# A change to a kernel

A Trainium2 kernel in raw Bass. Each change is traced through the code before it is run; then its result is given, and at the end why.

## The inputs

From the reference program:

~~~python
D_MODEL = 1024
BATCH = 1
SEQ = 256
DEPTH = 2
CHUNK = 64
Q_BLOCK = 128
NORM_EPS = 1e-6
DA_HEADS = 4
DA_DK = 64
DA_DV = 2 * DA_DK
HG_HEADS = 4
HG_DK = 128
HG_DV = 128
ML_HEADS = 4
ML_DK = 128
ML_DV = 128
ML_CONV = 4
N_BRANCH = 3
BRANCH_W = 512
D_FF = 2816
N_EXPERTS = 8
TOP_K = 2
N_DENSE = (DEPTH + 1) // 2
N_MOE = DEPTH // 2
A_QK = DA_HEADS * DA_DK
COLS = (('a_q1', A_QK), ('a_q2', A_QK), ('a_k1', A_QK), ('a_k2', A_QK),
        ('a_v', DA_HEADS * DA_DV),
        ('b_q', HG_HEADS * HG_DK), ('b_f', HG_HEADS * HG_DK),
        ('b_i', HG_HEADS * HG_DV), ('b_g', HG_HEADS * HG_DV),
        ('c_qk', 2 * ML_HEADS * ML_DK), ('c_v', ML_HEADS * ML_DV),
        ('c_o', ML_HEADS * ML_DV), ('c_i', ML_HEADS), ('c_f', ML_HEADS),
        ('gate', N_BRANCH * D_MODEL))
COL_NAMES = tuple(n for n, _ in COLS)
COL_OFFSETS = tuple(int(v) for v in np.cumsum([s for _, s in COLS])[:-1])
D_IN = sum(s for _, s in COLS)
HEAD_DIM = 64
BLOCK = 128
def setup_inputs(seed=0):
    out = dict(first_inputs(seed))
    for name, value in second_inputs(seed + 1).items():
        if name != "x":
            out[name + "_2"] = value
    return out
def setup_inputs(seed=0):
    import zlib
    import numpy as np
    out = dict(_drawn_inputs(seed))
    spreads = {}
    factors = {'norm1_w': 4.677,
     'norm2_w': 2.999,
     'c_conv_b': 6.889,
     'a_qnorm_w': 8.0,
     'a_knorm_w': 7.431,
     'a_lambda_q1': 4.753,
     'a_lambda_k1': 4.701,
     'a_lambda_q2': 5.926,
     'a_lambda_k2': 5.13,
     'a_subln_w': 8.0,
     'b_lb_logits': 3.675,
     'b_gnorm_w': 8.0,
     'c_igate_b': 64.0,
     'c_norm_w': 8.0,
     'moe_router_b': 6.972,
     'norm_g_2': 8.0,
     'fox_q_norm_2': 8.0,
     'fox_k_norm_2': 8.0,
     'dsw_q_norm_2': 8.0,
     'dsw_k_norm_2': 8.0}
    for name, (base, spread) in spreads.items():
        noise = np.random.default_rng([zlib.crc32(name.encode()), seed]).standard_normal(out[name].shape)
        drawn = base * np.exp(spread * noise) if base else spread * noise
        out[name] = __import__('jax').numpy.asarray(drawn.astype(out[name].dtype))
    for name, factor in factors.items():
        out[name] = (out[name] * factor).astype(out[name].dtype)
    return out
~~~

## The kernel

This version passes the check below. Parts that the changes do not touch are left out, as marked.

~~~python
import math
from contextlib import ExitStack, contextmanager
import numpy as np
import concourse.bass as bass
from concourse import mybir
F32 = mybir.dt.float32
I32 = mybir.dt.int32
ACT = mybir.ActivationFunctionType
ALU = mybir.AluOpType
X = mybir.AxisListType.X
P = 128
D = 1024
KC = D // P
T = 2
S = T * P
DEPTH = 2
UNIT = 2048
UC = UNIT // KC
RING = 11
RING_MIX = 7
D_FF = 2816
FG = D_FF // UC
NE = 8
EXPERT_UNITS = 3 * FG
EPS = 1e-6
NEG = -1e30
HEADS = 4
# ... lines 28 to 31 left out
QUADS = 4
# ... lines 33 to 47 left out
for _name, _n in [("c", KC), ("bmod", 2 * 48), ("n1", 2 * KC), ("n2", 2 * KC), ("router", KC * NE),
# ... lines 49 to 51 left out
    COLS[_name] = (sum(n for _, n in COLS.values()), _n)
N_COLS = sum(n for _, n in COLS.values())
ROWS = {}
# ... lines 55 to 69 stand in the diff
    after = [("fox", 0, j) for j in range(4 * QUADS)] + [("foxo", 0, j) for j in range(4)]
    after += [("dsw", 0, j) for j in range((3 * DG + 1) * QUADS)] + [("dswo", 0, j) for j in range(4)]
    return before, experts, after
def ring_plan():
# ... lines 74 to 88 stand in the diff
    def __init__(self, sem):
        self.sem, self.n, self.turn = sem, 0, 0
    def more(self, n=1):
        self.n += n
        return self.sem, self.n + self.turn
    def at(self, n):
        return self.sem, n + self.turn
@contextmanager
def turns(eng, times, per):
    with eng.Fori(0, times) as i:
# ... lines 99 to 102 left out
        for c, n in per.items():
            assert c.n - start[c] == n, (c.sem, c.n - start[c], n)
            c.turn, c.n = 0, start[c] + n * times
# ... lines 106 to 111 stand in the diff
            return ctx.enter_context(nc.sbuf_tensor(name, list(shape), dt))
        def sem(name):
            return ctx.enter_context(nc.semaphore(name))
        ring = sb("ring", P, RING, UNIT)
        W = ring[:, RING_MIX:RING, :].rearrange("p a b -> p (a b)")
        x = sb("x_rows", P, T, D)
        hT = sb("hT", P, KC, S)
        RW = 2560
        RA = sb("RA", P, T, RW)
        RB = sb("RB", P, T, RW)
        YT = sb("YT", P, 3, HEADS, S)
        QT2 = sb("QT2", P, 3072)
        gates_row = sb("gates_row", P, 2, D)
        colt = sb("colt", P, N_COLS)
        rowt = sb("rowt", P, N_ROWS)
        ident = sb("ident", P, P)
        ones = sb("ones", P, P)
        tri = sb("tri", P, P)
        causal = sb("causal", P, S)
        causalT = sb("causalT", P, P)
        dist = sb("dist", P, S)
        lev = sb("lev", P, len(LEVELS), P)
# ... lines 134 to 147 stand in the diff
        sinr = sb("sinr", P, T, ROT)
        posi = sb("posi", P, T, dt=I32)
        idx = sb("idx", P, S, dt=I32)
        idx2 = sb("idx2", P, S, dt=I32)
        iotaf = sb("iotaf", P, P)
        most = sb("most", P, 1, dt=I32)
        negS = small[:, 192:200]
        sumS = small[:, 200:208]
        recS = small[:, 208:216]
# ... lines 157 to 162 stand in the diff
            return colt[:, o:o + n]
        def row(name):
            o, n = ROWS[name]
            return rowt[:, o:o + n]
        landed = [sem(f"landed{s}") for s in range(RING)]
        unit_done = sem("unit_done")
        burst_for_dve = sem("burst_for_dve")
        burst_for_act = sem("burst_for_act")
        dve_took = sem("dve_took")
        act_took = sem("act_took")
        dve_gave_pe = sem("dve_gave_pe")
        act_gave_pe = sem("act_gave_pe")
        dve_gave_act = sem("dve_gave_act")
        act_gave_dve = sem("act_gave_dve")
        dve_step = sem("dve_step")
# ... lines 178 to 188 stand in the diff
        stages = ["mix0", "ffn0", "mix1", "moe", "fox", "dsw"]
        last = stages.index(stop) if stop else len(stages) - 1
        gain = {unit_done: EXPERT_UNITS, burst_for_act: FG + 1, burst_for_dve: 4,
                act_took: 2 * FG + 1, dve_took: FG + 5, dve_gave_pe: 2, dve_step: 12}
        full = {}
        def bank_of(eng, key, turn=None):
            bank, s, v = full[key]
            eng.wait_ge(s, v if turn is None else turn * gain[s] + v)
            return bank
        A_QT = W[:, 0:2048].rearrange("p (b s) -> p b s", b=8)
        A_SQ = W[:, 2048:3072]
        COND = W[:, 3072:4096].rearrange("p (k n) -> p k n", k=KC)
# ... lines 201 to 230 left out
        moe_sum = RB[:, :, 1024:2048]
# ... lines 232 to 241 left out
        ATT = [(t, h) for t in range(T) for h in range(4)]
        block = ctx.enter_context(nc.Block())
        @block.tensor
        def _(pe):
# ... lines 246 to 248 left out
            from_dve, from_act = Count(dve_gave_pe), Count(act_gave_pe)
            freed = {}
            state = {"unit": 0, "U": 0, "T": 0, "S": 0}
            def free(bank):
                if bank in freed:
                    c, n = freed[bank]
                    pe.wait_ge(*c.at(n))
# ... lines 256 to 261 left out
            def need(key):
                who, n = ticket[key]
                pe.wait_ge(*took[who].at(n))
            def next_bank(kind):
                banks = {"U": [0, 1], "T": [2, 3], "S": [4, 6]}[kind]
                b = banks[state[kind] % 2]
                state[kind] += 1
                free(b)
                if kind == "S":
                    free(b + 1)
                return b
            def landed_unit(turn=None, base_fill=None):
                u = state["unit"]
                state["unit"] += 1
                s, fill, _ = plan[u]
                if turn is None:
                    pe.wait_ge(landed[s], 16 * fill)
# ... lines 279 to 284 stand in the diff
                b = next_bank("U")
                for t in range(tiles):
                    for k in range(KC):
                        m = pe.matmul(ps[:, b, t * UC:(t + 1) * UC], lhs[:, k, t * P:(t + 1) * P],
                                      ring[:, s, k * UC:(k + 1) * UC], start=k == 0, stop=k == KC - 1)
                m.then_inc(unit_done, 1)
                unit_full(who, [b], key)
# ... lines 292 to 295 left out
            def finish(m, who, banks, key):
                c, sem_ = (for_dve, burst_for_dve) if who == "dve" else (for_act, burst_for_act)
                c.more()
                m.then_inc(sem_, 1)
                full[key] = (banks[0], sem_, c.n)
                taken_by(who, banks, key)
# ... lines 302 to 306 left out
            def norm_T(tag, src):
                for t in range(T):
                    pe.wait_ge(*from_dve.more())
                    for g in range(2):
# ... lines 311 to 316 stand in the diff
                    b = next_bank("U")
                    for k in range(KC):
                        m = pe.matmul(ps[:, b, 0:UC], COND[:, k, :], ring[:, s, k * UC:(k + 1) * UC],
                                      start=k == 0, stop=k == KC - 1)
                    m.then_inc(unit_done, 1)
                    unit_full("dve", [b], ("mod", l, j))
            def diff_attention(l):
                QT = A_QT
                for t in range(T):
                    pe.wait_ge(*from_dve.more())
# ... lines 327 to 330 left out
                for t in range(T):
                    nk = (t + 1) * P
                    def score(h):
# ... lines 334 to 339 left out
                        finish(m, "dve", [b], ("aS", l, t, h))
                    score(0)
                    bo = 5 + 2 * t
# ... lines 343 to 350 stand in the diff
                        need(("aA", l, t, h))
                        if h == 0:
# ... lines 353 to 358 left out
            def y_T(l, br):
                for t in range(T):
                    pe.wait_ge(*from_dve.more())
                    transposes("dve", ("yT", l, br, t), [(Y_A, Y_B, Y_C)[br][:, t, i, :] for i in range(4)])
            def hgrn(l):
                Qb, Kb, Qp, Kp, att, attx = B_Q, B_K, B_QP, B_KP, B_ATT, B_ATTX
                for i in range(2):
                    for t in range(T):
# ... lines 367 to 372 stand in the diff
                        rows_unit("act", ("c", l, n + 1))
                    else:
                        gates(l, range(0, 1))
                    pe.wait_ge(*from_dve.more())
                    q, k = (Qb, Kb) if n == 0 else (Qp, Kp)
                    for t in range(T):
                        b = next_bank("S")
                        for h in range(HEADS):
# ... lines 381 to 384 left out
                pe.wait_ge(*from_dve.more())
# ... lines 386 to 411 left out
            def mlstm(l):
# ... lines 413 to 433 left out
                for h in range(HEADS):
                    b = next_bank("S")
# ... lines 436 to 441 stand in the diff
                    vv = lambda t_: RA[:, t_, 1024 + h * CV:1024 + (h + 1) * CV]
                    b = next_bank("T")
# ... lines 444 to 447 left out
            def merge(l, br):
                need(("yT", l, br, T - 1))
                for j in range(2):
# ... lines 451 to 456 left out
                    m.then_inc(unit_done, 1)
                    unit_full("dve", [b, b + 1], ("branch", l, br, j))
            def project(tag, src_ready):
                for t in range(T):
                    pe.wait_ge(*from_dve.more())
                    for g in range(2):
                        transposes("act", (tag, t, g), [src_ready(t, 4 * g + i) for i in range(4)])
                need((tag, T - 1, 1))
# ... lines 465 to 479 stand in the diff
                y_T(l, 1)
                mlstm(l)
                merge(l, 0)
                gates(l, range(8, 12))
# ... lines 484 to 489 stand in the diff
                for g in range(2):
                    b = next_bank("T")
# ... lines 492 to 507 left out
            def swiglu(l, turn=None):
                tiles = T if turn is None else 1
                def down(g):
# ... lines 511 to 520 left out
                    m.then_inc(unit_done, 1)
# ... lines 522 to 527 left out
                for g in range(FG):
# ... lines 529 to 532 left out
                    if turn is not None and g == 2:
                        pe.wait_ge(*from_dve.more())
                        transposes("act", ("spread", l), [pick_w[:, t, :] for t in range(T)])
                    if turn is not None and g == FG - 1:
# ... lines 537 to 542 stand in the diff
                    taken_by("dve", [4 + 2 * t, 5 + 2 * t], ("y", l, t))
                if turn is not None:
                    scatter(l)
            def ffn(l):
# ... lines 547 to 556 left out
                pe.wait_ge(*from_dve.more())
# ... lines 558 to 567 left out
                pe.wait_ge(unit_done, done.n)
                pe.wait_ge(most_known, 1)
                more = pe.value_load(most[0:1, 0:1], min_val=0, max_val=S)
                before = {c: c.n for c in (done, for_act, for_dve)}
                with pe.If(more > P):
                    experts(2)
                with pe.Else():
                    for c, n in before.items():
                        pe.sem_inc(c.sem, c.n - n)
            def all_taken():
                for c in took.values():
                    pe.wait_ge(c.sem, c.n)
                freed.clear()
            def experts(l):
# ... lines 582 to 587 left out
                with turns(pe, NE, {c: gain[c.sem] for c in
# ... lines 589 to 630 left out
            def fox():
# ... lines 632 to 640 left out
                pe.wait_ge(*from_dve.more())
# ... lines 642 to 647 left out
                def turn_rows(qd):
                    QA = F_QA
                    pe.wait_ge(*from_dve.more())
# ... lines 651 to 662 left out
            def dsw():
# ... lines 664 to 666 left out
                def turn_rows(qd):
                    rows = (RA, RB)[qd % 2]
                    pe.wait_ge(*from_dve.more())
# ... lines 670 to 695 left out
            state["end"] = state["unit"]
            ticket["units"] = state["unit"]
        @block.sync
# ... lines 699 to 706 stand in the diff
            units = ticket["units"]
            def kind(u):
                return 0 if u is None else 2 if u >= n_before else 1
# ... lines 710 to 717 stand in the diff
            while u < min(units, n_before):
                load(u)
                u += 1
            def expert_loads(base):
                for k in range(RING):
                    load(base + k, n_before + k)
# ... lines 724 to 730 stand in the diff
                for k in range((NE - 1) * EXPERT_UNITS + RING, n_experts):
                    load(base + k, n_before + k)
            if units > n_before:
                expert_loads(n_before)
                for s in range(RING):
                    sp.wait_ge(landed[s], 16 * max(f for s_, f, _ in plan[:n_before + n_experts] if s_ == s))
                sp.wait_ge(most_known, 1)
# ... lines 738 to 740 left out
                with sp.Else():
                    for s in range(RING):
                        sp.sem_inc(landed[s], 16 * (n_experts // RING))
                for u in range(n_before + 2 * n_experts, units):
                    load(u, u - n_experts)
            for t in range(T):
                sp.wait_ge(out_ready, 1)
                sp.dma_start(out_d[t * P:(t + 1) * P, :], x[:, t, :]).then_inc(out_written, 16)
            sp.wait_ge(out_written, 16 * T)
        @block.gpsimd
        def _(pool):
            n = [0]
            def link(ins):
                n[0] += 1
                ins.then_inc(pool_step, 1)
                pool.wait_ge(pool_step, n[0])
            link(pool.memset(ones[:, :], 1.0))
            link(pool.memset(ident[:, :], 0.0))
            link(pool.affine_select(out=ident[:, :], in_=ident[:, :], compare_op=ALU.not_equal, fill=1.0,
                                    base=0, pattern=[[-1, P]], channel_multiplier=1))
            link(pool.affine_select(out=tri[:, :], in_=ones[:, :], compare_op=ALU.is_ge, fill=0.0,
                                    base=0, pattern=[[1, P]], channel_multiplier=-1))
            link(pool.memset(causal[:, :], 0.0))
            link(pool.affine_select(out=causal[:, P:S], in_=causal[:, P:S], compare_op=ALU.is_ge, fill=NEG,
                                    base=0, pattern=[[-1, P]], channel_multiplier=1))
            link(pool.memset(causalT[:, :], 0.0))
            link(pool.affine_select(out=causalT[:, :], in_=causalT[:, :], compare_op=ALU.is_ge, fill=NEG,
                                    base=0, pattern=[[1, P]], channel_multiplier=-1))
            link(pool.memset(sel[:, :, :], 0.0))
            link(pool.affine_select(out=sel[:, :, :], in_=sel[:, :, :], compare_op=ALU.not_equal, fill=1.0,
                                    base=0, pattern=[[-1, HEADS], [0, P]], channel_multiplier=1))
# ... lines 772 to 774 left out
            link(pool.affine_select(out=dist[:, P:S], in_=dist[:, P:S], compare_op=ALU.is_ge, fill=0.0,
                                    base=0, pattern=[[-1, P]], channel_multiplier=1))
            link(pool.affine_select(out=dmask[:, 0, 0:P], in_=dmask[:, 0, 0:P], compare_op=ALU.is_ge, fill=0.0,
                                    base=0, pattern=[[1, P]], channel_multiplier=-1))
            link(pool.tensor_tensor(dist[:, P:S], dist[:, P:S], dmask[:, 0, 0:P], ALU.add))
            link(pool.affine_select(out=dist[:, P + 64:S], in_=dist[:, P + 64:S], compare_op=ALU.is_ge,
                                    fill=-NEG, base=-64, pattern=[[0, 64]], channel_multiplier=1))
# ... lines 782 to 791 left out
            pool.memset(junk[:, :], 0.0).then_inc(masks_made, 1)
        @block.scalar
        def _(act):
            step, took = Count(act_step), Count(act_took)
            gave_pe, gave_dve = Count(act_gave_pe), Count(act_gave_dve)
            from_dve = Count(dve_gave_act)
            def link(ins, c=step):
                ins.then_inc(c.sem, 1)
                act.wait_ge(*c.more())
            def fn(out, in_, func, **kw):
                return nc.scalar.activation(out, in_, func, **kw)
            def taken(key):
                who, n = ticket[key]
                act.wait_ge({"dve": dve_took, "act": act_took}[who], n)
            def rows_out(key, dst, func=ACT.Copy, turn=None):
                b = bank_of(act, key, turn)
                tiles = dst.shape[1]
                link(fn(dst, ps[:, b, 0:tiles * UC].rearrange("p (t c) -> p t c", t=tiles), func), took)
# ... lines 810 to 812 left out
            def root(a):
                act.wait_ge(*from_dve.more())
                link(fn(a, a, ACT.Sqrt), gave_dve)
            def norm_T(first=False):
                if not first:
                    act.wait_ge(*from_dve.more())
                for t in range(T):
                    link(fn(RB[:, t, 0:D], x[:, t, :], ACT.Square, accum_out=ssx[:, t:t + 1]), gave_dve)
                root(ssx)
# ... lines 822 to 828 left out
            def constants():
                act.wait_ge(*from_dve.more())
                link(fn(lamt[:, 0:4], small[:, 0:4], ACT.Exp), gave_dve)
                act.wait_ge(*from_dve.more())
                link(fn(lbc[:, 2, :], lbc[:, 3, :], ACT.Sigmoid, scale=-1.0))
                softplus_of_minus_abs(lbc[:, 4, :], lbc[:, 3, :], gave_dve)
                act.wait_ge(*from_dve.more())
                link(fn(sinr[:, :, :], sinr[:, :, :], ACT.Sin))
                link(fn(cosr[:, :, :], cosr[:, :, :], ACT.Sin), gave_dve)
            def diff_attention(l):
                root(meansq[:, 0:32])
                for t in range(T):
                    nk = (t + 1) * P
                    for h in range(HEADS):
                        act.wait_ge(*from_dve.more())
                        link(fn(A_E[:, 0:nk], A_S[:, 0:nk], ACT.Exp, bias=negS[:, 0:1],
# ... lines 845 to 850 stand in the diff
                if j < 4:
                    rows_out(("c", l, j), RA[:, :, j * UC:(j + 1) * UC])
# ... lines 853 to 864 left out
            def hgrn(l):
# ... lines 866 to 870 left out
                if l > 0:
                    act.wait_ge(*from_dve.more())
# ... lines 873 to 875 left out
                for i in range(len(LEVELS)):
                    act.wait_ge(*from_dve.more())
# ... lines 878 to 883 left out
                act.wait_ge(*from_dve.more())
# ... lines 885 to 892 left out
            def mlstm(l):
# ... lines 894 to 899 left out
                act.wait_ge(*from_dve.more())
                link(fn(C_EM4, C_EM4, ACT.Exp, scale=-1.0), gave_pe)
                act.wait_ge(*from_dve.more())
                link(fn(C_QK, C_QK, ACT.Silu), gave_pe)
                for h in range(HEADS):
                    act.wait_ge(*from_dve.more())
# ... lines 906 to 917 left out
            def mixer(l):
                norm_T(first=l == 0)
                for j in range(6):
# ... lines 921 to 929 stand in the diff
                project(f"m{l}")
            def swiglu(l, turn=None):
                tiles = T if turn is None else 1
# ... lines 933 to 936 left out
                    rows_out(("w1", l, g), gate_h[:, g % 2, 0:tiles * UC].rearrange("p (t c) -> p t c", t=tiles),
                             ACT.Silu, turn)
# ... lines 939 to 943 left out
            def ffn(l):
# ... lines 945 to 948 left out
                act.wait_ge(*from_dve.more())
                link(fn(comb[:, :, :], comb[:, :, :], ACT.Exp), gave_dve)
                def experts(l):
# ... lines 952 to 956 left out
                before = took.n
                with act.If(more > P):
                    experts(2)
                with act.Else():
                    act.sem_inc(act_took, took.n - before)
# ... lines 962 to 966 left out
            def attention(groups, tag, qd, name, units, turned):
                def exps(n):
                    t, _ = ATT[n]
                    act.wait_ge(*from_dve.more())
# ... lines 971 to 1015 left out
            mixer(0)
# ... lines 1017 to 1025 stand in the diff
            if want("fox"):
                fox()
            if want("dsw"):
                dsw()
        @block.vector
        def _(dve):
# ... lines 1032 to 1037 stand in the diff
                dve.wait_ge(*c.more())
            def taken(key, turn=None):
                _, n = ticket[key]
                dve.wait_ge(act_took, n if turn is None else turn * gain[act_took] + n)
            def tt(out, a, b, op, c=step):
                link(v.tensor_tensor(out, a, b, op), c)
            def ts(out, a, s1, s2, op0, op1=None, c=step):
                if op1 is None:
                    link(v.tensor_scalar(out, a, s1, None, op0), c)
                else:
                    link(v.tensor_scalar(out, a, s1, s2, op0, op1), c)
            def stt(out, a, s_, b, op0, op1, c=step):
                link(v.scalar_tensor_tensor(out, a, s_, b, op0, op1), c)
# ... lines 1051 to 1063 left out
            def norm_T(tag, scale, shift, between=None):
                for t in range(T):
                    dve.wait_ge(*from_act.more())
                inverse_root(ssx, D)
                for t in range(T):
                    ts(RB[:, t, 0:D], x[:, t, :], ssx[:, t:t + 1], None, ALU.mult, c=gave_pe)
                if between:
                    between()
                for t in range(T):
                    for g in range(2):
                        b = bank_of(dve, (tag, t, g))
                        for i in range(4):
                            k = 4 * g + i
                            o, src = hT[:, k, t * P:(t + 1) * P], ps[:, b, i * P:(i + 1) * P]
                            c = took if i == 3 else step
                            if shift is None:
                                ts(o, src, scale[:, k:k + 1], None, ALU.mult, c=c)
                            else:
                                ts(o, src, scale[:, k:k + 1], shift[:, k:k + 1], ALU.mult, ALU.add, c=c)
            def constants():
# ... lines 1084 to 1124 left out
                ts(w, cosr[:, :, :], math.pi, -two_pi, ALU.is_gt, ALU.mult)
                tt(cosr[:, :, :], cosr[:, :, :], w, ALU.add)
                ts(cosr[:, :, :], cosr[:, :, :], 3.1415925, -3.1415925, ALU.min, ALU.max)
# ... lines 1128 to 1148 stand in the diff
                for t in range(T):
                    square_sums(meansq[:, 4 * t:4 * t + 4], Y[:, t, :, :].rearrange("p h d -> p (h d)"),
                                sq[:, 0:512], HEADS, HD)
# ... lines 1152 to 1162 left out
            def diff_attention(l):
# ... lines 1164 to 1177 left out
                for t in range(T):
                    nk = (t + 1) * P
                    for h in range(HEADS):
# ... lines 1181 to 1186 left out
                        link(v.reciprocal(recS[:, 0:2], sumS[:, 0:2]))
                        tt(recS[:, 1:2], recS[:, 1:2], lamt[:, 4 + l:5 + l], ALU.mult)
# ... lines 1189 to 1201 stand in the diff
                if l > 0:
                    for h in range(HEADS):
                        ts(B_QP[:, h, :], B_E[:, h, :], lbc[:, 3, h:h + 1], None, ALU.subtract)
# ... lines 1205 to 1248 left out
            def mlstm(l):
# ... lines 1250 to 1275 left out
                for h in range(HEADS):
                    stt(C_G[:, 0:P], C_M[:, h, 0:P], -1.0, causalT[:, :], ALU.mult, ALU.add)
# ... lines 1278 to 1283 stand in the diff
                    o = ps[:, b, :].rearrange("p (t c) -> p t c", t=T)
                    den = small[:, 272:274]
# ... lines 1286 to 1311 left out
            def add_rows(tag, gate=None):
                tmp = RB[:, :, 2048:2304]
                for j in range(4):
                    b = bank_of(dve, (tag, j))
                    if gate is None:
                        link(v.tensor_copy(tmp, view(b, T, UC)), took)
                    else:
                        g = gate[:, j * UC:(j + 1) * UC].unsqueeze(1).broadcast_to([P, T, UC])
                        tt(tmp, view(b, T, UC), g, ALU.mult, c=took)
                    o = x[:, :, j * UC:(j + 1) * UC]
                    tt(o, o, tmp, ALU.add, c=gave_act if j == 3 else step)
            def mixer(l):
# ... lines 1324 to 1336 stand in the diff
                hgrn(l)
                mlstm(l)
                merge(l, 0)
                y_T(l, 2, col("cnorm", l))
# ... lines 1341 to 1347 stand in the diff
                    taken(("w1", l, g), turn)
                    b = bank_of(dve, ("w3", l, g), turn)
                    tt(hid[:, g % 2, 0:tiles, :], view(b, tiles, UC),
# ... lines 1351 to 1356 stand in the diff
                       c=gave_pe if t else step)
            def picked(l, name, turn=None):
                for g in range(2):
# ... lines 1360 to 1367 stand in the diff
                link(v.tensor_copy(w9[:, :, 0:NE], w_all))
                link(v.memset(w9[:, :, NE:NE + 1], 0.0))
                picks(0)
                picked(l, "pick0")
                with turns(dve, NE, {c: gain[c.sem] for c in (took, step, gave_pe)}) as i:
# ... lines 1373 to 1383 left out
                    for t in range(T):
                        b = bank_of(dve, ("back", l, t), i)
# ... lines 1386 to 1400 stand in the diff
                lg = ps[:, b, 0:T * NE].rearrange("p (t e) -> p t e", t=T)
                tt(comb[:, :, :], lg, row("rb").unsqueeze(1).broadcast_to([P, T, NE]), ALU.add, c=took)
# ... lines 1403 to 1431 left out
                before = {c: c.n for c in (took, step, gave_pe)}
                with dve.If(more > P):
                    experts(2)
                with dve.Else():
# ... lines 1436 to 1442 stand in the diff
                dve.wait_ge(*from_act.more())
                def score(n):
# ... lines 1445 to 1563 left out
            v.memset(junk[:, 0:1], 0.0).then_inc(out_ready, 1)
# ... lines 1565 to 1569 left out
def lay_out(inp):
    before, experts, after = stream_plan()
# ... lines 1572 to 1574 left out
    starts = {n: [c for lo, hi in spans for c in range(lo, hi, UC)]
              for n, spans in (("a", W_IN_A), ("b", W_IN_B), ("c", W_IN_C))}
# ... lines 1577 to 1583 stand in the diff
        elif name == "gate":
            stream[u] = unit_of(w_in[l], W_IN_GATE + j * UC)
        elif name == "branch":
# ... lines 1587 to 1602 left out
    def put(name, a, lo=0):
# ... lines 1604 to 1642 left out
~~~

## The check

Each version is built for the chip and then run in the instruction-level simulator with its race detector on. The run must end, and the outputs must be finite and agree with the reference within bounds. A version can fail by a data race, a semaphore race, a deadlock, NaN or inf, wrong values, a read of memory that it has not written, or a refusal by the build. The simulator fills memory that was never written with NaN and refuses most reads of bytes that still belong to an earlier tile.

## Change 1, to the kernel above

~~~diff
--- before.py
+++ after.py
@@ -55,15 +55,22 @@
 for _name, _n in [("lam", 2 * 4 * AK), ("rb", NE), ("foxbf", 16), ("dswg", 2 * DG * 64)]:
     ROWS[_name] = (sum(n for _, n in ROWS.values()), _n)
 N_ROWS = sum(n for _, n in ROWS.values())
+FFN_PARTS = [([(0, j) for j in range(20, 24)] + [(1, j) for j in range(24)])[(3 * g + 1) * (g > 0):3 * g + 4]
+             for g in range(FG - 1)]
 def stream_plan():
     def mixer(l):
-        parts = [("mod", 0, 8), ("a", 0, 6), ("b", 0, 8), ("mod", 8, 24), ("c", 0, 8), ("gate", 0, 8),
-                 ("branch", 0, 2), ("gate", 8, 12), ("branch", 2, 6), ("out", 0, 4)]
-        return [(name, l, j) for name, lo, hi in parts for j in range(lo, hi)]
+        first = [("mod", l, j) for j in range(8)] if l == 0 else []
+        pairs = [(name, l, j + o) for j in range(8) for name, o in (("b", 0), ("part", 8))[:2 - l]]
+        parts = [("gate", 0, 6), ("part", 16, 17), ("gate", 6, 7), ("part", 17, 18), ("gate", 7, 8),
+                 ("part", 18, 20), ("branch", 0, 2), ("gate", 8, 12), ("branch", 2, 6), ("out", 0, 4)]
+        return (first + [("a", l, j) for j in range(6)] + pairs + [("c", l, j) for j in range(8)]
+                + [(name, l, j) for name, lo, hi in parts for j in range(lo, hi) if name != "part" or l == 0])
     def ffn(name, e):
         u = [("w1" + name, e, 0), ("w3" + name, e, 0)]
         for g in range(1, FG):
             u += [("w1" + name, e, g), ("w3" + name, e, g), ("w2" + name, e, g - 1)]
+            if name == "f":
+                u += [("part", *p) for p in FFN_PARTS[g - 1]]
         return u + [("w2" + name, e, FG - 1)]
     before = mixer(0) + ffn("f", 0) + mixer(1)
     experts = [u for e in range(NE) for u in ffn("m", e)]
@@ -74,15 +81,18 @@
     before, experts, after = stream_plan()
     experts = experts * 2
     fills, last, out = [0] * RING, [None] * RING, []
-    at = 0
-    for name, _, _ in before + experts + after:
-        n = RING if name[:2] in ("w1", "w2", "w3") else RING_MIX
+    at, freed = 0, {"part": 0, "": 0}
+    for name, l, j in before + experts + after:
+        in_ffn = name[:2] in ("w1", "w2", "w3") or (name == "part" and (l == 1 or j >= 20))
+        n = RING if in_ffn else RING_MIX
         if out and n != kind:
             at = 0
         kind, s = n, at % n
         fills[s] += 1
         out.append((s, fills[s], last[s]))
-        last[s] = len(out) - 1
+        who = name if name in freed else ""
+        freed[who] += 1
+        last[s] = (len(out) - 1, who, freed[who])
         at += 1
     return out
 class Count:
@@ -106,6 +116,12 @@
 def two_blocks(nc, stream, cols_d, rows_d, bgate_d, x_d, pos_d, out_d, stop=None):
     n_before, n_experts, n_after = (len(u) for u in stream_plan())
     plan = ring_plan()
+    names = stream_plan()[0]
+    part_units = {(l, j): u for u, (name, l, j) in enumerate(names) if name == "part"}
+    n_parts = len(part_units)
+    parts_order = list(dict.fromkeys((l, j // 4) for l, j in part_units))
+    parts_at = {p: n for n, p in enumerate(parts_order)}
+    parts_by = {g: [(l, j // 4) for l, j in (FFN_PARTS[g - 2] if g >= 2 else []) if j % 4 == 3] for g in range(FG)}
     ctx = ExitStack()
     with ctx:
         def sb(name, *shape, dt=F32):
@@ -134,14 +150,15 @@
         dmask = sb("dmask", P, DG, S)
         sel = sb("sel", HEADS, HEADS, P)
         cond = sb("cond", P, KC)
-        modc = sb("modc", P, 48)
-        A1 = sb("A1", P, KC)
-        A2 = sb("A2", P, KC)
+        modc_l = [sb(f"modc{l}", P, 48) for l in range(DEPTH)]
+        A1_l = [sb(f"A1{l}", P, KC) for l in range(DEPTH)]
+        A2_l = [sb(f"A2{l}", P, KC) for l in range(DEPTH)]
         junk = sb("junk", P, P)
         small = sb("small", P, 512)
         lamt = sb("lamt", P, 8)
         lbc = sb("lbc", P, 6, HEADS)
         qc66 = sb("qc66", P, 2)
+        part_sum = sb("part_sum", P, 4 * UC)
         aT_sb = sb("aT_sb", P, 2, P)
         comb = sb("comb", P, T, NE)
         cosr = sb("cosr", P, T, ROT)
@@ -157,6 +174,8 @@
         meansq = small[:, 128:176]
         ssx = small[:, 448:450]
         ps = ctx.enter_context(nc.psum_tensor("ps", [P, 8, 512], F32))
+        PART = [part_sum[:, :], QT2[:, 2048:3072]]
+        gates_l = [gates_row[:, :, :], QT2[:, 0:2048].rearrange("p (a b) -> p a b", a=2)]
         psS = [ps[:, 4:6, :].rearrange("p a b -> p (a b)"), ps[:, 6:8, :].rearrange("p a b -> p (a b)")]
         def col(name, lo=0, n=1):
             o = COLS[name][0] + lo
@@ -178,11 +197,11 @@
         act_step = sem("act_step")
         pool_step = sem("pool_step")
         most_known = sem("most_known")
+        part_done = sem("part_done")
         masks_made = sem("masks_made")
         inputs_in = sem("inputs_in")
         bgate_in = sem("bgate_in")
         work_free = sem("work_free")
-        gates_free = sem("gates_free")
         out_ready = sem("out_ready")
         out_written = sem("out_written")
         ticket = {}
@@ -279,6 +298,8 @@
                 else:
                     pe.wait_ge(landed[s], turn * (16 * 3) + 16 * fill)
                 return s
+            def skip_unit():
+                state["unit"] += 1
             def rows_unit(who, key, turn=None, tiles=T, lhs=None):
                 lhs = hT if lhs is None else lhs
                 s = landed_unit(turn)
@@ -311,6 +332,21 @@
                         transposes("dve", (tag, t, g),
                                    [src[:, t, (4 * g + i) * P:(4 * g + i + 1) * P] for i in range(4)])
                 need((tag, T - 1, 1))
+            def mod_spread(l, part):
+                pe.wait_ge(part_done, 4 * parts_at[l, part] + 4)
+                acc = PART[parts_at[l, part] % 2]
+                if part in (2, 5):
+                    for i in range(2):
+                        b = next_bank("T")
+                        m = pe.matmul(ps[:, b, :], ones[:, :], acc[:, 512 * i:512 * (i + 1)],
+                                      start=True, stop=True)
+                        finish(m, "dve", [b], ("modp", l, part, i))
+                else:
+                    b = next_bank("T")
+                    for i in range(8):
+                        m = pe.matmul(ps[:, b, i:i + 1], acc[:, i * P:(i + 1) * P], ones[:, 0:1],
+                                      start=True, stop=True)
+                    finish(m, "dve", [b], ("modp", l, part, 0))
             def mod(l, units):
                 for j in units:
                     s = landed_unit()
@@ -343,8 +379,12 @@
                     for h in range(HEADS):
                         if h + 1 < HEADS:
                             score(h + 1)
-                        n = 8 + 2 * (HEADS * t + h)
-                        mod(l, range(n, n + 2))
+                        n = HEADS * t + h
+                        rows_unit("act", ("b", l, n))
+                        if l == 0:
+                            skip_unit()
+                        if l == 0 and n == 5:
+                            mod_spread(0, 2)
                         pe.wait_ge(*from_dve.more())
                         a = A_W[:, h % 2, :]
                         transposes("act", ("aA", l, t, h), [a[:, i * P:(i + 1) * P] for i in range(t + 1)])
@@ -367,6 +407,8 @@
                         transposes("act", ("bT", l, i, t),
                                    [RB[:, t, 512 * i + j * P:512 * i + (j + 1) * P] for j in range(4)])
                 y_T(l, 0)
+                if l == 0:
+                    mod_spread(0, 3)
                 rows_unit("act", ("c", l, 0))
                 for n in range(len(LEVELS) + 1):
                     if n + 1 < C_UNITS:
@@ -436,6 +478,8 @@
                     pe.matmul(ps[:, b, 0:S], QK[:, 4 + h, 0:P], QK[:, h, :], start=True, stop=True)
                     m = pe.matmul(ps[:, b, S:S + P], QK[:, 4 + h, P:S], QK[:, h, P:S], start=True, stop=True)
                     finish(m, "dve", [b, b + 1], ("cw", l, h))
+                    if l == 0:
+                        skip_unit()
                     gates(l, range(min(6 + h, C_UNITS), min(7 + h, C_UNITS)))
                     need(("cw", l, h))
                     Wt = C_W
@@ -465,15 +509,13 @@
                 for j in range(4):
                     rows_unit("dve", (tag + "o", j))
             def mixer(l):
-                pe.wait_ge(*from_dve.more())
-                mod(l, range(8))
                 if l == 0:
+                    pe.wait_ge(*from_dve.more())
+                    mod(l, range(8))
                     pe.wait_ge(masks_made, 1)
                 norm_T(f"n1{l}", RB)
                 for j in range(6):
                     rows_unit("act", ("a", l, j))
-                for j in range(8):
-                    rows_unit("act", ("b", l, j))
                 diff_attention(l)
                 hgrn(l)
                 gates(l, range(2, 3))
@@ -484,6 +526,8 @@
                 y_T(l, 2)
                 merge(l, 1)
                 merge(l, 2)
+                if l == 0:
+                    mod_spread(0, 4)
                 project(f"m{l}", lambda t, i: RA[:, t, i * P:(i + 1) * P])
             def gather(l, first):
                 pe.wait_ge(*from_dve.more())
@@ -537,6 +581,11 @@
                         gather(l, False)
                     if g >= 1:
                         down(g - 1)
+                    if turn is None and g >= 1:
+                        for _ in FFN_PARTS[g - 1]:
+                            skip_unit()
+                        for part in parts_by[g]:
+                            mod_spread(*part)
                 turn_rows(FG - 1)
                 down(FG - 1)
                 for t in range(tiles):
@@ -699,8 +748,9 @@
         def _(sp):
             sp.dma_start(colt[:, :], cols_d).then_inc(inputs_in, 16)
             sp.dma_start(rowt[:, :], rows_d.broadcast_to([P, N_ROWS])).then_inc(inputs_in, 16)
-            sp.dma_start(gates_row[:, :, :].rearrange("p a b -> p (a b)"),
-                         bgate_d[0:1, :].broadcast_to([P, 2 * D])).then_inc(bgate_in, 16)
+            for l in range(DEPTH):
+                sp.dma_start(gates_l[l].rearrange("p a b -> p (a b)"),
+                             bgate_d[l:l + 1, :].broadcast_to([P, 2 * D])).then_inc(bgate_in, 16)
             sp.dma_start(posi[:, :], pos_d).then_inc(inputs_in, 16)
             for t in range(T):
                 sp.dma_start(x[:, t, :], x_d[t * P:(t + 1) * P, :]).then_inc(inputs_in, 16)
@@ -710,8 +760,8 @@
             def load(u, at=None):
                 s, _, prev = plan[u]
                 if prev is not None:
-                    sp.wait_ge(unit_done, prev + 1)
-                if s >= RING_MIX and kind(u) != kind(prev):
+                    sp.wait_ge(part_done if prev[1] else unit_done, prev[2])
+                if s >= RING_MIX and kind(u) != kind(prev and prev[0]):
                     sp.wait_ge(work_free, kind(u))
                 sp.dma_start(ring[:, s, :], stream[u if at is None else at, :, :]).then_inc(landed[s], 16)
             u = 0
@@ -724,7 +774,7 @@
                 with sp.Fori(0, NE - 1) as i:
                     for k in range(EXPERT_UNITS):
                         s = plan[base + RING + k][0]
-                        sp.wait_ge(unit_done, i * EXPERT_UNITS + (base + k + 1))
+                        sp.wait_ge(unit_done, i * EXPERT_UNITS + (base - n_parts + k + 1))
                         sp.dma_start(ring[:, s, :],
                                      stream[bass.ds(i * EXPERT_UNITS + (n_before + RING + k), 1), :, :]
                                      .squeeze(0)).then_inc(landed[s], 16)
@@ -845,6 +895,9 @@
                                 accum_out=sumS[:, 0:1]))
                         link(fn(A_E[:, nk:2 * nk], A_S[:, nk:2 * nk], ACT.Exp, bias=negS[:, 1:2],
                                 accum_out=sumS[:, 1:2]), gave_dve)
+                        n = HEADS * t + h
+                        rows_out(("b", l, n), RB[:, :, n * UC:(n + 1) * UC],
+                                 ACT.Silu if n in (2, 3, 6, 7) else ACT.Copy)
                         blocks_out(("aA", l, t, h), aT_sb[:, 0:t + 1, :], t + 1)
                 root(meansq[:, 0:8])
             def c_rows(l, j):
@@ -921,9 +974,6 @@
                     if l == 0 and j == 2:
                         constants()
                     rows_out(("a", l, j), RA[:, :, j * UC:(j + 1) * UC])
-                for j in range(8):
-                    rows_out(("b", l, j), RB[:, :, j * UC:(j + 1) * UC],
-                             ACT.Silu if j in (2, 3, 6, 7) else ACT.Copy)
                 diff_attention(l)
                 hgrn(l)
                 mlstm(l)
@@ -1017,9 +1067,6 @@
             if want("ffn0"):
                 ffn(0)
             if want("mix1"):
-                act.wait_ge(gates_free, 1)
-                act.dma_start(gates_row[:, :, :].rearrange("p a b -> p (a b)"),
-                              bgate_d[1:2, :].broadcast_to([P, 2 * D])).then_inc(bgate_in, 16)
                 mixer(1)
             if want("moe"):
                 ffn(1)
@@ -1032,6 +1079,7 @@
             step, took = Count(dve_step), Count(dve_took)
             gave_pe, gave_act = Count(dve_gave_pe), Count(dve_gave_act)
             from_act = Count(act_gave_dve)
+            part = Count(part_done)
             v = nc.vector
             def link(ins, c=step):
                 ins.then_inc(c.sem, 1)
@@ -1128,21 +1176,40 @@
                 ts(sinr[:, :, :], sinr[:, :, :], 3.1415925, -3.1415925, ALU.min, ALU.max, c=gave_act)
                 dve.wait_ge(*from_act.more())
             def mod(l, units):
+                modc = modc_l[l]
                 for j in units:
                     b = bank_of(dve, ("mod", l, j))
-                    part = j // 4
-                    if part in (2, 5):
-                        if j == 8:
-                            dve.wait_ge(bgate_in, 16 * (l + 1))
-                        o = gates_row[:, part // 3, (j % 4) * UC:(j % 4 + 1) * UC]
-                        tt(o, ps[:, b, 0:UC], o, ALU.add, c=took)
+                    for i in range(2):
+                        k = 2 * j + i
+                        link(v.scalar_tensor_tensor(junk[:, :], ps[:, b, i * P:(i + 1) * P], 1.0, ident[:, :],
+                                                    ALU.mult, ALU.mult, accum_out=modc[:, k:k + 1]),
+                             took if i else step)
+            def mod_part(l, j):
+                n = parts_at[l, j // 4]
+                if j % 4 == 0 and n >= 2:
+                    of = parts_order[n - 2]
+                    bank_of(dve, ("modp", *of, int(of[1] in (2, 5))))
+                s, fill, _ = plan[part_units[l, j]]
+                dve.wait_ge(landed[s], 16 * fill)
+                acc = PART[n % 2][:, (j % 4) * UC:(j % 4 + 1) * UC]
+                for k in range(KC):
+                    w = ring[:, s, k * UC:(k + 1) * UC]
+                    if k == 0:
+                        ts(acc, w, cond[:, 0:1], None, ALU.mult)
                     else:
-                        for i in range(2):
-                            k = 2 * j + i
-                            link(v.scalar_tensor_tensor(junk[:, :], ps[:, b, i * P:(i + 1) * P], 1.0, ident[:, :],
-                                                        ALU.mult, ALU.mult, accum_out=modc[:, k:k + 1]),
-                                 took if i else step)
+                        stt(acc, w, cond[:, k:k + 1], acc, ALU.mult, ALU.add, c=part if k == KC - 1 else step)
+            def mod_spread(l, p):
+                if p in (2, 5):
+                    dve.wait_ge(bgate_in, 16 * DEPTH)
+                    for i in range(2):
+                        b = bank_of(dve, ("modp", l, p, i))
+                        g = gates_l[l][:, p // 3, 512 * i:512 * (i + 1)]
+                        tt(g, ps[:, b, :], g, ALU.add, c=took)
+                else:
+                    b = bank_of(dve, ("modp", l, p, 0))
+                    link(v.tensor_copy(modc_l[l][:, 8 * p:8 * p + 8], ps[:, b, 0:8]), took)
             def mod_bias(l, lo, A, norm):
+                modc = modc_l[l]
                 tt(modc[:, lo:lo + 16], modc[:, lo:lo + 16], col("bmod", l * 48 + lo, 16), ALU.add)
                 stt(A[:, :], modc[:, lo + 8:lo + 16], 1.0, col(norm, l * KC, KC), ALU.add, ALU.mult)
             def head_norm(Y, sq, gate=None):
@@ -1189,13 +1256,17 @@
                         a = A_W[:, h % 2, 0:nk]
                         ts(a, A_E[:, 0:nk], recS[:, 0:1], None, ALU.mult)
                         stt(a, A_E[:, nk:2 * nk], recS[:, 1:2], a, ALU.mult, ALU.add, c=gave_pe)
-                        n = 8 + 2 * (HEADS * t + h)
-                        mod(l, range(n, n + 2))
+                        if l == 0:
+                            n = HEADS * t + h
+                            mod_part(0, 8 + n)
+                            if n == 5:
+                                mod_spread(0, 2)
                     b = bank_of(dve, ("aO", l, t))
                     link(v.tensor_copy(Y_A[:, t, :, :], view(b, HEADS)), took)
                 head_norm(Y_A, A_SQ)
-                mod_bias(l, 24, A2, "n2")
                 y_T(l, 0, col("subln", l), 1.0 - lam_init)
+                if l == 0:
+                    mod_spread(0, 3)
             def hgrn(l):
                 dve.wait_ge(*from_act.more())
                 stt(B_E, B_B, 0.0, B_E, ALU.min, ALU.subtract)
@@ -1278,6 +1349,8 @@
                     ts(C_G[:, P:S], C_M[:, h, P:S], -1.0, None, ALU.mult)
                     stt(C_G[:, S:S + P], C_M[:, h, P:S], -1.0, causalT[:, :], ALU.mult, ALU.add, c=gave_act)
                     dve.wait_ge(*from_act.more())
+                    if l == 0:
+                        mod_part(0, 16 + h)
                     b = bank_of(dve, ("cw", l, h))
                     stt(C_W, ps[:, b, 0:384], HD ** -0.5, C_E, ALU.mult, ALU.mult, c=took)
                     b = bank_of(dve, ("cO", l, h))
@@ -1324,13 +1397,13 @@
                 if l == 0:
                     dve.wait_ge(inputs_in, 16 * 5)
                     dve.wait_ge(*from_act.more())
-                link(v.tensor_copy(COND, cond[:, :].unsqueeze(2).broadcast_to([P, KC, P])), gave_pe)
+                    link(v.tensor_copy(COND, cond[:, :].unsqueeze(2).broadcast_to([P, KC, P])), gave_pe)
                 def first_mod():
                     if l == 0:
                         dve.wait_ge(masks_made, 1)
-                    mod(l, range(8))
-                    mod_bias(l, 0, A1, "n1")
-                norm_T(f"n1{l}", A1, modc[:, 0:8], first_mod)
+                        mod(l, range(8))
+                    mod_bias(l, 0, A1_l[l], "n1")
+                norm_T(f"n1{l}", A1_l[l], modc_l[l][:, 0:8], first_mod)
                 if l == 0:
                     constants()
                 diff_attention(l)
@@ -1341,7 +1414,10 @@
                 merge(l, 1)
                 merge(l, 2)
                 v.memset(junk[:, 0:1], 0.0).then_inc(work_free, 1)
-                add_rows(f"m{l}o", gates_row[:, 0, :])
+                if l == 0:
+                    mod_spread(0, 4)
+                mod_bias(l, 24, A2_l[l], "n2")
+                add_rows(f"m{l}o", gates_l[l][:, 0, :])
             def hidden(l, turn=None):
                 tiles = T if turn is None else 1
                 for g in range(FG):
@@ -1351,6 +1427,11 @@
                        gate_h[:, g % 2, 0:tiles * UC].rearrange("p (t c) -> p t c", t=tiles), ALU.mult, c=took)
                     if turn is not None and g == FG - 3:
                         picks(1)
+                    if turn is None and g >= 1:
+                        for p in FFN_PARTS[g - 1]:
+                            mod_part(*p)
+                        for p in parts_by[g]:
+                            mod_spread(*p)
             def picks(e):
                 for t in range(T):
                     ts(pick[:, t, :], iotaf[:, :], pos9[:, t, e:e + 1], None, ALU.is_equal,
@@ -1360,8 +1441,8 @@
                     b = bank_of(dve, (name, l, g), turn)
                     for i in range(4):
                         k = 4 * g + i
-                        ts(hT[:, k, 0:P], ps[:, b, i * P:(i + 1) * P], A2[:, k:k + 1], modc[:, 24 + k:25 + k],
-                           ALU.mult, ALU.add, c=took if i == 3 else step)
+                        ts(hT[:, k, 0:P], ps[:, b, i * P:(i + 1) * P], A2_l[1][:, k:k + 1],
+                           modc_l[1][:, 24 + k:25 + k], ALU.mult, ALU.add, c=took if i == 3 else step)
             def experts(l):
                 ts(pos9[:, :, 0:NE], pos_all, -float(P * (l - 1)), None, ALU.add)
                 link(v.memset(pos9[:, :, NE:NE + 1], -1.0))
@@ -1386,15 +1467,13 @@
                         tt(moe_sum[:, t, :], ps[:, b:b + 2, :].rearrange("p a b -> p (a b)"), moe_sum[:, t, :],
                            ALU.add, c=took)
             def ffn(l):
-                norm_T(f"n2{l}", A2, modc[:, 24:32])
+                norm_T(f"n2{l}", A2_l[l], modc_l[l][:, 24:32])
                 if l == 0:
                     hidden(l)
                     bank_of(dve, ("y", l))
                     for t in range(T):
                         y = ps[:, 4 + 2 * t:6 + 2 * t, :].rearrange("p a b -> p (a b)")
-                        tt(RB[:, t, 0:D], y, gates_row[:, 1, :], ALU.mult, c=took)
-                        if t == T - 1:
-                            v.memset(junk[:, 0:1], 0.0).then_inc(gates_free, 1)
+                        tt(RB[:, t, 0:D], y, gates_l[0][:, 1, :], ALU.mult, c=took)
                         tt(x[:, t, :], x[:, t, :], RB[:, t, 0:D], ALU.add, c=gave_act if t else step)
                     return
                 b = bank_of(dve, "router")
@@ -1436,7 +1515,7 @@
                     for c, n in before.items():
                         dve.sem_inc(c.sem, c.n - n)
                 for t in range(T):
-                    tt(RB[:, t, 0:D], moe_sum[:, t, :], gates_row[:, 1, :], ALU.mult)
+                    tt(RB[:, t, 0:D], moe_sum[:, t, :], gates_l[1][:, 1, :], ALU.mult)
                     tt(x[:, t, :], x[:, t, :], RB[:, t, 0:D], ALU.add, c=gave_act if t else step)
             def attention(groups, tag, mask, scale, qd, norm_rows, turned):
                 rows, gate_at = (RA, RB)[qd % 2], 3 * groups * UC
@@ -1577,7 +1656,7 @@
     ffns = {"f": [inp[n] for n in ("ffn_w1", "ffn_w3", "ffn_w2")],
             "m": [inp[n][0] for n in ("moe_w1", "moe_w3", "moe_w2")]}
     for u, (name, l, j) in enumerate(units):
-        if name == "mod":
+        if name in ("mod", "part"):
             stream[u] = unit_of(w_mod[l], j * UC)
         elif name in starts:
             stream[u] = unit_of(w_in[l], starts[name][j])
~~~

### Trace

1. The hunks in order.
- Stream: `FFN_PARTS`, `stream_plan`; "part" units interleaved.
- `ring_plan`: `last[s]` becomes a triple with a count per kind of consumer.
- New tables `part_units`, `parts_order`, `parts_at`, `parts_by`.
- SBUF: `modc_l`, `A1_l`, `A2_l`, `part_sum`; `PART[1]` and `gates_l[1]` are views of `QT2`.
- Semaphores: `part_done` added, `gates_free` removed.
- PE: `skip_unit`, `mod_spread`, "b" rows moved into attention, skips in `mlstm` and `swiglu`, a wait in `mixer` made l == 0 only.
- SP: both bgate loads, new slot waits.
- ACT: "b" `rows_out` moved, bgate load dropped.
- DVE: `mod_part`, `mod_spread`, renamed `modc`/`A1`/`A2`/gate rows.
- `lay_out`: "part" filled like "mod".

2. Does PE consume in stream order? In mixer(0), pairs give b0, part8, b1, part9 ... b7, part15. PE does `rows_unit("act", ("b", l, n))` then `skip_unit()` for n = 0..7. The next parts follow gate 0-5: part16, gate6, part17, gate7, part18, part19. In `mlstm`, h=0 skips then takes gate 6, h=1 skips then takes gate 7, h=2 and 3 skip only. For l=1, `[:2 - l]` leaves only b, and no skip runs. These match.

3. FFN parts: FG = 11, a list of 28. g=0 gives 0:4, g=1 gives 4:7, g=8 gives 25:28, g=9 gives nothing. So at loop index 1 come (0,20..23), at 2 (1,0..2), at 9 (1,21..23). `parts_by` lags one trip: (0,5) at 2; (1,0) at 4; (1,1) at 5; (1,2) at 6; (1,3) at 8; (1,4) at 9; (1,5) at 10. All ten parts are spread once, 16 + 24 = 40 units.

4. Slot release. `freed["part"]` counts 1..40 in the order in which `mod_part` increments `part_done` (at k == KC - 1). `freed[""]` equals the old index + 1 minus parts so far, and PE increments `unit_done` only for non-part units. The expert loop waits for `base - n_parts + k + 1`, the same count. The first `last[s]` is None, so `kind(prev and prev[0])` is 0; unit 0 gives a non-empty tuple, hence kind 1. Slots 7-10 first fill in ffn0 and wait `work_free` 1, then 2 for experts. DVE waits `landed[s]` at 16*fill before reading, and the next load of that slot waits `part_done`, so no two loads share a pending count.

5. Can the accumulator be overwritten while PE reads it? `PART[n % 2]` is reused at n+2. `mod_part` at j % 4 == 0 calls `bank_of` on the last matmul key of part n-2, so PE has finished. PE waits `part_done` at 4n+4: (0,2) 4, (0,3) 8, (0,4) 12, (0,5) 16, (1,5) 40. Both directions are closed.

6. Deadlock in FFN? The tightest trip is 4: DVE reaches (1,8), n=6, and waits for PE's spread of (1,0), which PE issues at trip 4 after `down(3)`. That spread needs `part_done` 20, reached by (1,3) at DVE trip 3; `down(3)` needs `hid` of trip 3, also done. At trip 8, (1,20) waits for the spread of (1,3), needing 32, reached by (1,15) at trip 7. Past the first eleven, each load reuses a slot 11 units back, nearly two trips earlier. There is no cycle.

7. Take counts. At n=5 PE has registered score aS(1,2) before the two spread banks, while DVE takes the spreads first. Say aS gets m+1 and the spreads m+2, m+3. The transposes aA(1,1) that reuse the first T bank wait m+2, met only after both spreads are taken. aA(1,2) would wait m+3, met when DVE takes aS(1,2), ahead of its own hand-over to PE. The S bank of aS(1,2) could be counted free early, yet the pass over `from_dve` and `need(("aA", ...))` precedes its next use. The body of `taken_by` is left out; under either reading no cycle appears. In FFN, w3 then spread matches on both engines, as does branch, (0,4), out at the mixer's end.

8. "b" rows in RB. Which wait protects PE's bT transposes of RB? ACT writes RB for b7 through `took`, waiting for completion, and only then does aA(1,3). PE's `need(("aA", l, t, h))` on that later count covers b7. The norm's RB reads by PE end before b0's matmuls complete. RB columns 0:2048 held b data throughout attention before, so attention keeps no scratch there. This closes.

9. Values. `acc[p,c]` sums cond[p,k]*w[p,k,c]; matmul with `ones[:, 0:1]` sums partitions, placing column i*P+m at partition m, column 8p+i. This is the layout that the diagonal extraction made. For parts 2 and 5 `ones[:, :]` broadcasts the sum to all rows, added to bgate. The eight single-column matmuls each start afresh in one bank; the Trainium skill's PSUM page says `first_mm` clears status bits over the bank and not data, so earlier columns survive. `ones` is ready because PE passed `masks_made`.

10. First reads. modc_l[0] columns 24:32 come from part 3, 32:40 from part 4, before `mod_bias(l, 24, ...)` at the mixer's end. modc_l[1] 0:16 and 24:40 are copied in ffn0, before mixer(1). gates_l[0][:,0] is ready at n=5, gates_l[0][:,1] at trip 2, gates_l[1] by trip 10. Both bgate loads count on `bgate_in`; DVE waits for 32, the full total. The COND `gave_pe` and its PE wait are both under l == 0, so counts stay paired.

11. QT2. gates_l[1] must survive from the start through moe. The views on lines 201-230 are left out, so other users of QT2 cannot be read; the printed lines show none before fox. 0:2048 and 2048:3072 do not overlap. DVE's last gate read precedes the x update handed to ACT.

12. Space grows by 4096 + 192 + 64 bytes. The total cannot be formed, as sizes are left out. The operands are SBUF fp32 with a [P,1] scalar, all from partition 0; each link waits for completion, so the chained in-place adds are ordered.

13. Nothing met so far fails. The riskiest new access is PE's read of `PART` against DVE's reuse, closed by `bank_of(dve, ("modp", *of, ...))`; what remains open is unseen QT2 use and the space total. The forecast is a pass.

Verdict before the run: it passes the check (chance of passing: 82 in 100).

### Result

The version passed the check. It also gave the right result on a Trainium2 chip.

## Why change 1 passed

A near version deadlocked:

~~~text
DeadlockException: Deadlock detected!
simulate(): machine quiescent with 7 timeline(s) still parked — deadlock:
  Core 0: PE waits for SP, SP waits for DVE, DVE waits for PE.
  The program has branches, so an instruction said to be still to come may never run.
  Core 0: PE is stuck at I-923 (EventSemaphore, just before kernel.py:309): landed3 (Sem103) is 96 and must be >= 112. SP I-6741 (DMACopy, kernel.py:767) would add 16, but SP is stuck at it; 36 more instructions would add to it.
[cut]
~~~

From that version to this one:

~~~diff
--- before.py
+++ after.py
@@ -62,8 +62,8 @@
         first = [("mod", l, j) for j in range(8)] if l == 0 else []
         pairs = [(name, l, j + o) for j in range(8) for name, o in (("b", 0), ("part", 8))[:2 - l]]
-        late = [("part", l, j) for j in range(16, 20)] if l == 0 else []
-        parts = [("gate", 0, 8), ("branch", 0, 2), ("gate", 8, 12), ("branch", 2, 6), ("out", 0, 4)]
-        return (first + [("a", l, j) for j in range(6)] + pairs + [("c", l, j) for j in range(8)] + late
-                + [(name, l, j) for name, lo, hi in parts for j in range(lo, hi)])
+        parts = [("gate", 0, 6), ("part", 16, 17), ("gate", 6, 7), ("part", 17, 18), ("gate", 7, 8),
+                 ("part", 18, 20), ("branch", 0, 2), ("gate", 8, 12), ("branch", 2, 6), ("out", 0, 4)]
+        return (first + [("a", l, j) for j in range(6)] + pairs + [("c", l, j) for j in range(8)]
+                + [(name, l, j) for name, lo, hi in parts for j in range(lo, hi) if name != "part" or l == 0])
     def ffn(name, e):
         u = [("w1" + name, e, 0), ("w3" + name, e, 0)]
@@ -415,7 +415,4 @@
                         rows_unit("act", ("c", l, n + 1))
                     else:
-                        if l == 0:
-                            for _ in range(4):
-                                skip_unit()
                         gates(l, range(0, 1))
                     pe.wait_ge(*from_dve.more())
@@ -482,4 +479,6 @@
                     m = pe.matmul(ps[:, b, S:S + P], QK[:, 4 + h, P:S], QK[:, h, P:S], start=True, stop=True)
                     finish(m, "dve", [b, b + 1], ("cw", l, h))
+                    if l == 0:
+                        skip_unit()
                     gates(l, range(min(6 + h, C_UNITS), min(7 + h, C_UNITS)))
                     need(("cw", l, h))
~~~

The easiest place to break was the ring of seven slots in the first mixer. Parts 16 to 19 are consumed by DVE only at `mod_part(0, 16 + h)` in `mlstm`, so their slots stay full until then.

The stream line `("gate", 0, 6), ("part", 16, 17), ("gate", 6, 7), ...` places part 16 at unit 44, slot 2. That slot is reloaded for unit 51, branch 1, which PE consumes after `mlstm`. Gates 6 and 7, units 45 and 47, reuse units 38 and 40 (gates 0 and 2), which PE itself frees.

In the near version, 8 + 6 + 16 + 8 = 38 units precede part 16. It takes slot 3 as fill 6, so `landed3` stands at 96. The next unit in that slot is 45, gate 3, needing 112: exactly PE's wait. SP's copy is held by `sp.wait_ge(part_done ...)` for part 16, value 9: slot 3 is below `RING_MIX`, so this is the only wait in that `load`, and the message has SP waiting for DVE, which alone adds to `part_done`. DVE reaches that part only after work that needs PE. The message prints the cycle but names neither SP's semaphore nor DVE's wait.

The deciding rule comes from the code: loads issue in stream order, and each waits for its slot's previous consumer.

The trace in hindsight. The forecast was right. Steps 2 and 4 carried most of it: skip order matches the stream, and each slot waits for its own kind of consumer. Step 6 tested the wait cycle only in the FFN's ring of 11; its counts 20 and 32 recount correctly. The mixer's ring of 7, where the near version stuck, was never run by hand, so the real risk was only partly closed.

Step 2's placing of gates 1 and 3 to 5, step 7 ("Say aS gets m+1"), step 8's claim about scratch and step 11's `QT2` users rest on left-out lines or a guess. The pass settles the space total and, for the simulated run, the early count of step 7 and `QT2`; the chip run confirms only the result there.

To carry over. When a second engine starts consuming units of an in-order ring, find for each such unit the next load of its slot (one ring length later, unless the ring size changes in between), and check that no engine needs that load, or any load queued behind it, before the unit's consumer can run. Do this for every ring size in use, here 7 as well as 11.
